# A change to a kernel

A Trainium2 kernel in Tile. Each change is traced through the code before it is run; then its result is given, and at the end why.

## The inputs

From the reference program:

~~~python
D_MODEL = 1024
BATCH = 1
SEQ = 512
DEPTH = 1
DEC_BATCH = 8
DEC_SEQ = 4
PAST_LEN = 4096
PAGE_SIZE = 128
N_ATT_HEADS = 4
QK_DIM = 64
V_DIM = 2 * QK_DIM
ATT_WIDTH = N_ATT_HEADS * V_DIM
GMLP_WIDTH = D_MODEL - ATT_WIDTH
N_GMLP_GROUPS = 4
GMLP_GROUP_CH = GMLP_WIDTH // N_GMLP_GROUPS
GMLP_CHUNK = 128
MIX_WIDTH = ATT_WIDTH + GMLP_WIDTH
Q_COLS = N_ATT_HEADS * 2 * QK_DIM
IN_COLS = 2 * Q_COLS + ATT_WIDTH + 2 * GMLP_WIDTH
D_FF = 4 * D_MODEL
Q_BLOCK = 128
EPS = 1e-6
kernel_name = "hymba_diffattn_chunkgmlp_decode_step"
_first_inputs = setup_inputs
_narrow_inputs = setup_inputs
~~~

The reference program's inputs, by name, type and shape:

~~~text
x_prompt: float32 [1, 512, 1024]
x_sample: float32 [8, 4, 1024]
cache_k: float32 [1, 320, 128, 4, 2, 64]
cache_v: float32 [1, 320, 128, 4, 128]
page_table: int32 [8, 32]
norm_mix: float32 [1, 1024]
w_in: float32 [1, 1024, 2560]
q_gain: float32 [1, 64]
k_gain: float32 [1, 64]
lambda_q1: float32 [1, 64]
lambda_k1: float32 [1, 64]
lambda_q2: float32 [1, 64]
lambda_k2: float32 [1, 64]
subln_gain: float32 [1, 128]
gv_gain: float32 [1, 4, 128]
w_spatial: float32 [1, 4, 128, 128]
b_spatial: float32 [1, 4, 128]
w_out: float32 [1, 1024, 1024]
norm_ffn: float32 [1, 1024]
w_up: float32 [1, 1024, 4096]
w_down: float32 [1, 4096, 1024]
~~~

## The kernel

This version passes the check below. Parts that the changes do not touch are left out, as marked.

~~~python
from contextlib import ExitStack
import concourse.bass as bass
import concourse.tile as tile
from concourse import mybir
from concourse._compat import with_exitstack
from concourse.masks import make_identity
F32 = mybir.dt.float32
F32R = mybir.dt.float32r
I32 = mybir.dt.int32
ACTF = mybir.ActivationFunctionType
ALU = mybir.AluOpType
AX = mybir.AxisListType
D = 1024
TP = 512
TS = 32
T = TP + TS
H = 4
NB = 8
NCH = 64
EPS = 1e-6
SCALE = 0.125
LAM_INIT = 0.2
NEG = -1.0e30
G1 = 4
NG = 8
LAG = 10
VB = 8
KVP = None
RAWB = 2
NQZ = 1
@with_exitstack
def kernel_body(
    ctx: ExitStack,
    tc: tile.TileContext,
    x_prompt, x_sample, cache_k, cache_v, page_table, norm_mix, w_in,
# ... lines 36 to 38 left out
):
    nc = tc.nc
    V, A, PE, G, SP = nc.vector, nc.scalar, nc.tensor, nc.gpsimd, nc.sync
# ... lines 42 to 46 left out
    wo = w_out.rearrange("a (k p) c -> p (a k) c", p=128)
    wu = w_up.rearrange("a (k p) c -> p (a k) c", p=128)
    wd = w_down.rearrange("a (k p) c -> p (a k) c", p=128)
    yp = y_prompt.rearrange("b (n p) d -> p (b n) d", p=128)
    ys = y_sample.rearrange("b t d -> (b t) d")
    kp = k_prompt.rearrange("a b (n p) h c d -> p (a b n) (h c d)", p=128)
    vp = v_prompt.rearrange("a b (n p) h d -> p (a b n) (h d)", p=128)
    kso = k_sample.rearrange("a b t h c d -> (a b t) (h c d)")
    vso = v_sample.rearrange("a b t h d -> (a b t) (h d)")
    gso = gv_sample.rearrange("a b t w -> (a b t) w")
    const = ctx.enter_context(tc.tile_pool(name="const", bufs=1))
    big = ctx.enter_context(tc.tile_pool(name="big", bufs=1))
    smp = ctx.enter_context(tc.tile_pool(name="smp", bufs=1))
    tp = ctx.enter_context(tc.tile_pool(name="tp", bufs=5))
    zp = ctx.enter_context(tc.tile_pool(name="zp", bufs=4))
    sm = ctx.enter_context(tc.tile_pool(name="sm", bufs=12))
    wp = ctx.enter_context(tc.tile_pool(name="wp", bufs=3))
    kvp = ctx.enter_context(tc.tile_pool(name="kvp", bufs=1))
    psd = ctx.enter_context(tc.tile_pool(name="psd", bufs=4, space=bass.MemoryType.PSUM))
    psx = ctx.enter_context(tc.tile_pool(name="psx", bufs=1, space=bass.MemoryType.PSUM))
    ring = {"i": 0, "tags": ("d",)}
    def dt_():
        tags = ring["tags"]
        tag = tags[ring["i"] % len(tags)]
        ring["i"] += 1
        if tag == "d":
            return psd.tile([128, 512], F32, tag="d", name="d")
        return psx.tile([128, 512], F32, tag=tag, name=tag, bufs=2 if tag == "S" else 1)
    def tt_():
        return tp.tile([128, T], F32, tag="t", name="t")
    def zt_():
        return zp.tile([128, 256], F32, tag="z", name="z")
    def zn_():
        return zp.tile([128, 256], F32, tag="zn", name="zn", bufs=8)
    def st_():
        return sm.tile([128, 24], F32, tag="s", name="s")
    def mm(out, lhsT, rhs, start, stop):
        PE.matmul(out, lhsT=lhsT, rhs=rhs, start=start, stop=stop)
    def bc(ap, n, k):
        return ap.unsqueeze(1).to_broadcast([n, k, ap.shape[-1]])
    Thi = big.tile([128, 8, T], F32R, name="Thi")
    Tlo = big.tile([128, 8, T], F32R, name="Tlo")
    R = [big.tile([128, 4 * T], F32, tag=f"r{i}", name=f"r{i}") for i in range(4)]
# ... lines 90 to 98 left out
    idt = const.tile([128, 128], F32, name="idt")
    ones = const.tile([128, 128], F32, name="ones")
    causal = const.tile([128, 128], F32, name="causal")
    Rm = const.tile([128, 128], F32, name="Rm")
    Em = const.tile([128, 32], F32, name="Em")
    strip = const.tile([128, 2, 60], F32, name="strip")
    selb = [const.tile([128, 64], F32, name=f"selb{i}") for i in range(2)]
    mpb = const.tile([128, 4], F32, name="mpb")
    mh = const.tile([128, 4], F32, name="mh")
    maskn = const.tile([64, 32], F32, name="maskn")
    bdm = const.tile([32, 32], F32, name="bdm")
    pf = const.tile([128, 8], F32, name="pf")
    idxK = const.tile([128, NCH], I32, name="idxK")
    idxV = const.tile([128, NCH, 4], I32, name="idxV")
    gcol = const.tile([128, 32], F32, name="gcol")
    bhalf = const.tile([128, 4], F32, name="bhalf")
    wT = const.tile([128, 4, 128], F32, name="wT")
    wTs = const.tile([32, 4, 32], F32, name="wTs")
    bsr = const.tile([32, 20], F32, name="bsr")
    qg = const.tile([128, 64], F32, name="qg")
    kg = const.tile([128, 64], F32, name="kg")
    sg = const.tile([128, 128], F32, name="sg")
    gg = R[3][:, 0:512]
    ssb = [const.tile([128, 24], F32, name=f"ssb{i}") for i in range(2)]
    neglam = const.tile([128, 1], F32, name="neglam")
    lamsgn = const.tile([64, 1], F32, name="lamsgn")
    qz = [const.tile([128, 16, 32], F32, name=f"qz{i}") for i in range(NQZ)]
    spk = smp.tile([128, 8, 64], F32R, name="spk")
    qT4 = smp.tile([32, 16, 32], F32, name="qT4")
    qTs = smp.tile([128, 4, 32], F32, name="qTs")
    kTs = smp.tile([128, 4, 32], F32, name="kTs")
    mixs = smp.tile([32, 512], F32, name="mixs")
    gvs = smp.tile([32, 512], F32, tag="gvs", name="gvs")
    On = smp.tile([64, 512], F32, name="On")
    oacc = smp.tile([64, 512], F32, name="oacc")
    ml = smp.tile([64, 32], F32, name="ml")
    WL = []
    for c0 in (0, 256, 2048, 2304, 1536, 1792, 512, 768, 1024, 1280):
        for hf in range(2):
            WL.append(wi[:, 4 * hf:4 * hf + 4, c0:c0 + 256])
    def add_wo():
        for c0 in range(0, 1024, 256):
            for hf in range(2):
                WL.append(wo[:, 4 * hf:4 * hf + 4, c0:c0 + 256])
    def add_group(g):
        for pr in range(2):
            for hf in range(2):
                c0 = g * 512 + pr * 256
                WL.append(wu[:, 4 * hf:4 * hf + 4, c0:c0 + 256])
        for dp in range(4):
            WL.append(wd[:, 4 * g:4 * g + 4, dp * 256:dp * 256 + 256])
    add_wo()
    seq = []
    for g in range(G1):
        if g == G1 - 1:
            seq.append(("wos", 0))
            add_wo()
        seq.append(("prompt", g))
        add_group(g)
    ex = list(range(G1))
    for g in range(G1, NG):
        if ex:
            seq.append(("sample", ex[0]))
            add_group(ex.pop(0))
        seq.append(("joint", g))
        add_group(g)
    raws = {}
    cvt = {}
    st = {"raw": 0, "cv": 0, "use": 0}
    def w_issue():
        i = st["raw"]
        if i < len(WL):
            t = wp.tile([128, 4, 256], F32, tag="raw", name="raw", bufs=RAWB)
            SP.dma_start(out=t, in_=WL[i])
            raws[i] = t
            st["raw"] += 1
    def w_conv():
        i = st["cv"]
        if i < len(WL):
            raw = raws.pop(i)
            hi = wp.tile([128, 4, 256], F32R, tag="wh", name="wh")
            lo = wp.tile([128, 4, 256], F32R, tag="wl", name="wl")
            A.copy(out=hi, in_=raw)
            V.tensor_tensor(out=lo, in0=raw, in1=hi, op=ALU.subtract)
            cvt[i] = (hi, lo)
            st["cv"] += 1
            w_issue()
    def w_get():
        i = st["use"]
        st["use"] += 1
        return cvt.pop(i)
    pend = [[] for _ in range(8)]
    def later(fn, d=1):
        pend[d - 1].append(fn)
    def flush():
        todo = pend.pop(0)
        pend.append([])
        for fn in todo:
            fn()
    def rsqrt(x, eps):
        n, k = x.shape
        a, b = st_(), st_()
        y, t = a[:n, 0:k], b[:n, 0:k]
        yi = y.bitcast(I32)
        V.tensor_scalar(out=x, in0=x, scalar1=eps, scalar2=None, op0=ALU.add)
        V.tensor_scalar(out=yi, in0=x.bitcast(I32), scalar1=1, scalar2=None, op0=ALU.logical_shift_right)
        V.tensor_scalar(out=yi, in0=yi, scalar1=-1.0, scalar2=float(0x5F3759DF), op0=ALU.mult, op1=ALU.add)
        for i in range(3):
            V.tensor_tensor(out=t, in0=y, in1=y, op=ALU.mult)
            V.scalar_tensor_tensor(out=t, in0=t, scalar=-0.5, in1=x, op0=ALU.mult, op1=ALU.mult)
            V.scalar_tensor_tensor(out=x if i == 2 else y, in0=t, scalar=1.5, in1=y, op0=ALU.add, op1=ALU.mult)
    def rms_stat(src, n, ss, col):
        t = tt_()
        for k in range(2):
            A.activation(out=t[:n, 0:512], in_=src[:, 512 * k:512 * k + 512], func=ACTF.Square, scale=1.0 / 32.0,
                         accum_out=ss[:n, col + k:col + k + 1])
    def rms_scale(srcs, n):
        ss = st_()
        m = len(srcs)
        for i, src in enumerate(srcs):
            rms_stat(src, n, ss, 4 + 2 * i)
        sv = ss[:n, 4:4 + 2 * m].rearrange("p (m k) -> p m k", k=2)
        V.tensor_tensor(out=ss[:n, 0:m], in0=sv[:, :, 0], in1=sv[:, :, 1], op=ALU.add)
        rsqrt(ss[:n, 0:m], EPS)
        return ss
    def head_stat(ps, n, ss):
        zn = zn_()
        A.copy(out=zn[:n], in_=ps)
        sq = zt_()
        A.activation(out=sq[:n], in_=ps, func=ACTF.Square, scale=SCALE)
        V.tensor_reduce(out=ss, in_=sq[:n].rearrange("p (g d) -> p g d", g=4), axis=AX.X, op=ALU.add)
        return zn
    def head_norm(zn, n, ss, gain):
        zv = zn[:n].rearrange("p (g d) -> p g d", g=4)
        V.tensor_tensor(out=zv, in0=zv, in1=ss.unsqueeze(2).to_broadcast([n, 4, 64]), op=ALU.mult)
        if gain is not None:
            V.tensor_tensor(out=zv, in0=zv, in1=bc(gain[:n], n, 4), op=ALU.mult)
    def gelu2(ps, n):
        c = zt_()
        A.activation(out=c[:n], in_=ps, func=ACTF.Square)
        V.scalar_tensor_tensor(out=c[:n], in0=c[:n], scalar=1.0 / 0.044715, in1=ps, op0=ALU.add, op1=ALU.mult)
        A.activation(out=c[:n], in_=c[:n], func=ACTF.Tanh, scale=0.7978845608028654 * 0.044715)
        g2 = zn_()
        V.scalar_tensor_tensor(out=g2[:n], in0=c[:n], scalar=1.0, in1=ps, op0=ALU.add, op1=ALU.mult)
        return g2
    def gv_stat(ps, n, ss):
        g2 = gelu2(ps, n)
        sq = zt_()
        A.activation(out=sq[:n], in_=g2[:n], func=ACTF.Square, scale=128.0 ** -0.5)
        V.tensor_reduce(out=ss, in_=sq[:n].rearrange("p (g d) -> p g d", g=2), axis=AX.X, op=ALU.add)
        return g2
    def gv_norm(g2, n, ss, g0, dst):
        for j in range(2):
            cs = slice((g0 + j) * 128, (g0 + j) * 128 + 128)
            V.scalar_tensor_tensor(out=dst[:, cs], in0=g2[:n, j * 128:j * 128 + 128], scalar=ss[:, j:j + 1],
                                   in1=gg[:n, cs], op0=ALU.mult, op1=ALU.mult)
    def pack(psv, n):
        A.copy(out=spk[:, 0:n, 0:32], in_=psv)
        V.tensor_tensor(out=spk[:, 0:n, 32:64], in0=psv, in1=spk[:, 0:n, 0:32], op=ALU.subtract)
    def packed(hiw, low, kts, ps, first, last):
        for i, (a, b) in enumerate(kts):
            for w, rhs in enumerate((hiw, low)):
                mm(ps, spk[:, a, :], rhs[:, b, :], first and i == 0 and w == 0, last and i == len(kts) - 1 and w == 1)
    def combine(ps):
        zs = zn_()
        A.copy(out=zs[0:32], in_=ps[32:64, 0:256])
        V.tensor_tensor(out=zs[0:32], in0=ps[0:32, 0:256], in1=zs[0:32], op=ALU.add)
        return zs
    def setup():
        ptb = R[2].bitcast(I32)[:, 0:256].rearrange("p (n q) -> p n q", q=4)
        xs = smp.tile([32, 1024], F32, tag="xs", name="xs")
        gm = kvp.tile([128, 1024], F32, tag="pp", name="gm")
        xt = kvp.tile([128, 4, 1024], F32, tag="kt", name="xt")
# ... lines 272 to 275 left out
        SP.dma_start(out=gm, in_=norm_mix.to_broadcast([128, 1024]))
        w_issue()
        SP.dma_start(out=ptb, in_=page_table.rearrange("b l -> (b l)").unsqueeze(0).to_broadcast([128, 256]).rearrange("p (n q) -> p n q", q=4))
        w_issue()
        for t in range(4):
            SP.dma_start(out=xt[:, t, :], in_=xp[:, t, :])
            if t == 1 and RAWB > 2:
                w_issue()
        SP.dma_start(out=qg, in_=q_gain.to_broadcast([128, 64]))
# ... lines 285 to 296 left out
        F = R[2][:, 256:1152].rearrange("p (f m) -> p f m", f=7)
# ... lines 298 to 316 left out
        ps = dt_()
# ... lines 318 to 353 left out
        ps = dt_()
# ... lines 355 to 366 left out
        ps = dt_()
# ... lines 368 to 376 left out
        ps = dt_()
# ... lines 378 to 391 left out
    def gK(n):
        if n < NCH:
            t = kvp.tile([128, 2048], F32, tag="kraw", name="kraw", bufs=2)
            G.indirect_dma_start(out=t, out_offset=None, in_=ck,
                                 in_offset=bass.IndirectOffsetOnAxis(ap=idxK[:, n:n + 1], axis=0))
            kr[n] = t
    def gV(n):
        if n < NCH:
            for q in range(4):
                t = kvp.tile([128, 512], F32, tag="v", name="v", bufs=VB)
                G.indirect_dma_start(out=t, out_offset=None, in_=cv,
                                     in_offset=bass.IndirectOffsetOnAxis(ap=idxV[:, n, q:q + 1], axis=0))
                vr[n, q] = t
    def k_tr(n):
        m, jj = divmod(n, 2)
        if jj == 0:
            ktp[m] = kvp.tile([128, 2, 16, 4, 32], F32, tag="kt", name="kt")
        V.transpose(out=ktp[m][:, jj].rearrange("p f i s -> p i f s"),
                    in_=kr.pop(n).rearrange("p (i f d) -> p i f d", i=4, f=16))
        gK(n + 2)
    def qz_fill(b):
        t = qz[b % NQZ]
        for q in range(4):
            for c in range(2):
                V.tensor_copy(
                    out=t[32 * q:32 * q + 32].rearrange("p (h x e) m -> p h x e m", x=2, e=2)[:, :, c, :, 8 * q + 4 * c:8 * q + 4 * c + 4],
                    in_=qT4.rearrange("p (h x e) m -> p h x e m", x=2, e=2)[:, :, c, :, 4 * b:4 * b + 4])
    def scores(m):
        b, pj = divmod(m, 4)
        if pj == 0:
            qz_fill(b)
        if pj % 2 == 0:
            Sb[b, pj // 2] = psx.tile([128, 512], F32, tag="S", name="S", bufs=2)
        S = Sb[b, pj // 2]
        kt = ktp.pop(m)
        for s in range(4):
            for h in range(4):
                mm(S[32 * h:32 * h + 32, 256 * (pj % 2):256 * (pj % 2) + 256].rearrange("p (j x) -> p j x", j=2),
                   qz[b % NQZ][:, 4 * h + s, :], kt[:, :, 4 * h + s].rearrange("p j i s -> p j (i s)"), s == 0, s == 3)
    def sm1(b):
        a = st_()
        for k in range(2):
            V.tensor_reduce(out=a[:, k:k + 1], in_=Sb[b, k], axis=AX.X, op=ALU.max)
        V.tensor_tensor(out=a[:, 0:1], in0=a[:, 0:1], in1=a[:, 1:2], op=ALU.max)
        V.tensor_scalar(out=a[:, 4:8], in0=mpb, scalar1=a[:, 0:1], scalar2=None, op0=ALU.mult)
        aux[b] = a
    def sm2(b):
        a = aux.pop(b)
        ps = dt_()
        mm(ps[:, 0:4], Rm, a[:, 4:8], True, True)
        mc = smp.tile([128, 4], F32, tag="mc", name="mc", bufs=2)
        V.tensor_reduce(out=mc[:, 0:1], in_=ps[:, 0:4], axis=AX.X, op=ALU.max)
        V.tensor_scalar(out=mc[:, 1:2], in0=mc[:, 0:1], scalar1=-SCALE, scalar2=None, op0=ALU.mult)
        P = kvp.tile([128, 1024], F32, tag="pp", name="P")
        for k in range(2):
            A.activation(out=P[:, 512 * k:512 * k + 512], in_=Sb.pop((b, k)), func=ACTF.Exp, bias=mc[:, 1:2],
                         scale=SCALE, accum_out=mc[:, 2 + k:3 + k])
        V.tensor_tensor(out=mc[:, 2:3], in0=mc[:, 2:3], in1=mc[:, 3:4], op=ALU.add)
        lm = smp.tile([128, 8], F32, tag="lm", name="lm", bufs=2)
        V.tensor_scalar(out=lm[:, 0:4], in0=mh, scalar1=mc[:, 2:3], scalar2=None, op0=ALU.mult)
        V.tensor_scalar(out=lm[:, 4:8], in0=mh, scalar1=mc[:, 0:1], scalar2=0.25, op0=ALU.mult, op1=ALU.mult)
        Pt[b] = P
        aux[b] = lm
    def ptr(b, k):
        if k == 0:
            PTt[b] = kvp.tile([128, 8, 4, 4, 8], F32, tag="ptt", name="PT")
        ps = dt_()
# ... lines 459 to 462 left out
        for i in range(4):
            dst = PTt[b][:, 4 * k + i].rearrange("p q h x -> p h q x")
            if i % 2:
                A.copy(out=dst, in_=pv[:, i])
            else:
                V.tensor_copy(out=dst, in_=pv[:, i])
    def av(n):
        b, j = divmod(n, 8)
        if j == 0:
            Ob[b] = psx.tile([128, 512], F32, tag="O", name="O")
        for q in range(4):
            mm(Ob[b][32 * q:32 * q + 32, :], PTt[b][:, j, q].rearrange("p h x -> p (h x)"), vr.pop((n, q)), j == 0, j == 7)
        gV(n + 2)
    def fin1(b):
        om = tt_()
        V.tensor_tensor(out=om[:, 0:512].rearrange("p (h d) -> p h d", h=4),
                        in0=Ob.pop(b).rearrange("p (h d) -> p h d", h=4),
                        in1=mpb.unsqueeze(2).to_broadcast([128, 4, 128]), op=ALU.mult)
        aux["om", b] = om
        sel = selb[b % 2]
        V.tensor_copy(out=sel.rearrange("p (c m) -> p c m", c=2), in_=strip[:, :, 28 - 4 * b:60 - 4 * b])
    def fin2(b):
        om, lm = aux.pop(("om", b)), aux.pop(b)
        sel = selb[b % 2]
        ps = dt_()
        mm(ps[0:64, :], sel, om[:, 0:512], True, True)
        ps2 = dt_()
        mm(ps2[0:64, 0:8], sel, lm, True, True)
        if b == 0:
            V.tensor_copy(out=oacc, in_=ps[0:64, :])
            V.tensor_copy(out=ml[:, 0:8], in_=ps2[0:64, 0:8])
        else:
            V.tensor_tensor(out=oacc, in0=oacc, in1=ps[0:64, :], op=ALU.add)
            V.tensor_tensor(out=ml[:, 0:8], in0=ml[:, 0:8], in1=ps2[0:64, 0:8], op=ALU.add)
    micro = []
    for n in range(NCH + LAG + 1):
        a, c = [], []
        if n >= 2 and n % 2 == 0 and n <= NCH:
            a.append((scores, (n // 2 - 1,)))
            if n % 8 == 0:
                a.append((sm1, (n // 8 - 1,)))
        m = n - LAG
        if 0 <= m < NCH:
            a.append((av, (m,)))
            if m % 8 == 7:
                a.append((fin1, (m // 8,)))
                c.append((fin2, (m // 8,)))
        if n >= 8 and n % 8 == 1 and n < NCH + 8:
            a.append((ptr, ((n - 9) // 8, 0)))
            c.append((ptr, ((n - 9) // 8, 1)))
        if n < NCH:
            c.append((k_tr, (n,)))
        if n >= 8 and n % 8 == 0 and n <= NCH:
            c.append((sm2, (n // 8 - 1,)))
        d = 0.5 if (n < LAG or n >= NCH) else 1.0
        micro.append((d / 2, a))
        micro.append((d / 2, c))
    kv = {"i": 0, "t": 0.0, "on": False, "q": False}
    TAU = [5.0]
    def pump(dt):
        if not kv["on"]:
            return
        kv["t"] += dt
        while kv["i"] < len(micro) and kv["t"] >= micro[kv["i"]][0] * TAU[0]:
            w, fs = micro[kv["i"]]
            if not kv["q"] and any(f is scores for f, _ in fs):
                kv["t"] = w * TAU[0]
                break
            kv["t"] -= w * TAU[0]
            kv["i"] += 1
            with tc.high_priority(KVP):
                for f, args in fs:
                    f(*args)
    def x_tile(xt, gm, t):
        ss = rms_scale([xt[:, t, :]], 128)
        V.scalar_tensor_tensor(out=xt[:, t, :], in0=xt[:, t, :], scalar=ss[:, 0:1], in1=gm, op0=ALU.mult,
                               op1=ALU.mult)
        for hf in range(2):
            ps = dt_()
            for k in range(4):
                kk = 4 * hf + k
                PE.transpose(ps[:, 128 * k:128 * k + 128], xt[:, t, 128 * kk:128 * kk + 128], idt)
            split(ps.rearrange("p (k t) -> p k t", k=4), 4 * hf, t)
    def split(psv, k0, t):
        hi = Thi[:, k0:k0 + 4, 128 * t:128 * t + 128]
        A.copy(out=hi, in_=psv)
        V.tensor_tensor(out=Tlo[:, k0:k0 + 4, 128 * t:128 * t + 128], in0=psv, in1=hi, op=ALU.subtract)
    def optB(ps, t, hiw, low, half):
        tok = slice(128 * t, 128 * t + 128)
        for b in range(4):
            k = 4 * half + b
            mm(ps, Thi[:, k, tok], hiw[:, b, :], half == 0 and b == 0, False)
            mm(ps, Thi[:, k, tok], low[:, b, :], False, False)
            mm(ps, Tlo[:, k, tok], hiw[:, b, :], False, half == 1 and b == 3)
    def tr_pair(zn, n, dst, scale):
        ps = dt_()
        for j in range(2):
            PE.transpose(ps[:, 128 * j:128 * j + n], zn[:n, 128 * j:128 * j + 128], idt[:n, :n])
        psv = ps[:, 0:256].rearrange("p (j t) -> p j t", j=2)[:, :, 0:n]
        if scale is None:
            A.copy(out=dst, in_=psv)
        else:
            A.activation(out=dst, in_=psv, func=ACTF.Copy, scale=scale)
    def finish_piece(kind, p, ss, items):
        cols = slice(256 * p, 256 * p + 256)
        w = 4 if kind in "qk" else 2
        n = max(i[1] for i in items)
        def stat():
            rsqrt(ss[:n, 0:w * len(items)], EPS if kind in "qk" else 4.0 * EPS)
        def norm(i):
            z, n, t = items[i]
            sc = ss[:n, w * i:w * i + w]
            if kind == "g":
                if t < 4:
                    gv_norm(z, n, sc, 2 * p, gv[:, t, :])
                else:
                    gv_norm(z, n, sc, 2 * p, gvs)
                    SP.dma_start(out=gso[:, cols], in_=gvs[:, cols])
                return
            gain = kg if kind == "k" else (qg if t == 4 else None)
            head_norm(z, n, sc, gain)
            if kind == "k":
                SP.dma_start(out=kp[:, t, cols] if t < 4 else kso[:, cols], in_=z[:n])
            if kind == "q" and t == 4:
                V.transpose(out=qT4[:, 8 * p:8 * p + 8, :], in_=z[0:32].rearrange("p (f d) -> p f d", f=8))
                kv["q"] = p == 1
        def tr(i):
            z, n, t = items[i]
            if kind == "g":
                return
            dst = (qT if kind == "q" else kT)[:, 2 * p:2 * p + 2, 128 * t:128 * t + 128] if t < 4 else \
                (qTs if kind == "q" else kTs)[:, 2 * p:2 * p + 2, :]
            tr_pair(z, n, dst, gcol[:, 20:21] if kind == "q" and t < 4 else None)
        later(stat)
        for i in range(len(items)):
            later(lambda i=i: norm(i), 1 + i // 2)
            later(lambda i=i: tr(i), 2 + i // 2)
    def post_u(g2, n, p, wts, src, bias, dst):
        ps = dt_()
        for j in range(2):
            g = 2 * p + j
            mm(ps[:n, 128 * j:128 * j + 128], wts[:, g, :], src[:, 128 * g:128 * g + 128], True, True)
        for j in range(2):
            g = 2 * p + j
            V.scalar_tensor_tensor(out=dst[:, 128 * g:128 * g + 128], in0=ps[:n, 128 * j:128 * j + 128],
                                   scalar=bias[:, g:g + 1], in1=g2[:n, 128 * j:128 * j + 128],
                                   op0=ALU.add, op1=ALU.mult)
    def post(kind, p, t, src, n, ss, items):
        cols = slice(256 * p, 256 * p + 256)
        if kind in "qk":
            i = len(items)
            items.append((head_stat(src, n, ss[:n, 4 * i:4 * i + 4]), n, t))
        elif kind == "g":
            i = len(items)
            items.append((gv_stat(src, n, ss[:n, 2 * i:2 * i + 2]), n, t))
        elif kind == "u":
            g2 = gelu2(src, n)
            if t < 4:
                later(lambda: post_u(g2, 128, p, wT, gv[:, t, :], bhalf, mix[:, t, :]))
            else:
                later(lambda: post_u(g2, 32, p, wTs, gvs, bsr[:, 16:20], mixs))
        elif t < 4:
            A.copy(out=vN[:, t, cols], in_=src)
            if p == 1:
                SP.dma_start(out=vp[:, t, :], in_=vN[:, t, :])
        else:
            vs = aux["vs"]
            V.tensor_copy(out=vs[:, cols], in_=src)
            SP.dma_start(out=vso[:, cols], in_=vs[:, cols])
    def in_proj(xt, gm, between):
        for pi in range(10):
            kind, p = "qgukv"[pi // 2], pi % 2
            if pi == 8:
                aux["vs"] = smp.tile([32, 512], F32, tag="gvs", name="vs")
            A_, B_ = w_get(), w_get()
# ... lines 638 to 675 left out
        for _ in range(5):
            flush()
    def new_tokens():
        vs = aux.pop("vs")
        ps = dt_()
        psv = ps[0:64, 0:128].rearrange("p (h s) -> p h s", h=4)
        for c in range(2):
            for h in range(4):
                mm(psv[32 * c:32 * c + 32, h, :], qTs[64 * c:64 * c + 64, h, :], kTs[64 * c:64 * c + 64, h, :], True, True)
        pn = tt_()
        pv = pn[0:64, 0:128].rearrange("p (h s) -> p h s", h=4)
        V.tensor_tensor(out=pv, in0=psv, in1=bc(maskn, 64, 4), op=ALU.add)
        V.tensor_reduce(out=ml[:, 8:12], in_=pv, axis=AX.X, op=ALU.max)
        V.tensor_tensor(out=pv, in0=pv, in1=ml[:, 8:12].unsqueeze(2).to_broadcast([64, 4, 32]), op=ALU.subtract)
        A.activation(out=pn[0:64, 0:128], in_=pn[0:64, 0:128], func=ACTF.Exp, scale=SCALE)
        V.tensor_reduce(out=ml[:, 12:16], in_=pv, axis=AX.X, op=ALU.add)
        yield 1.0
        ps = dt_()
        for h in range(4):
            PE.transpose(ps[0:32, 64 * h:64 * h + 64], pn[0:64, 32 * h:32 * h + 32], idt[0:64, 0:64])
        pT = zt_()
        A.copy(out=pT[0:32], in_=ps[0:32, 0:256])
        yield 0.5
        ps = dt_()
        for h in range(4):
            mm(ps[0:64, 128 * h:128 * h + 128], pT[0:32, 64 * h:64 * h + 64], vs[:, 128 * h:128 * h + 128], True, True)
        A.copy(out=On, in_=ps[0:64, :])
        yield 1.0
    def attn_a(i, h):
        nk = 128 * (i + 1)
        tok = slice(128 * i, 128 * i + 128)
        S = [dt_(), dt_()]
# ... lines 708 to 710 left out
        P = [tt_(), tt_()]
# ... lines 712 to 724 left out
    def attn_b(i, h):
        a = aux.pop(("a", i, h))
        ps = dt_()
        for s in range(i + 1):
            PE.transpose(ps[:, 128 * s:128 * s + 128], a[:, 128 * s:128 * s + 128], idt)
        at = tt_()
        A.copy(out=at[:, 0:128 * (i + 1)], in_=ps[:, 0:128 * (i + 1)])
        aux["at", i, h] = at
    def subln(o, n, done):
# ... lines 734 to 741 left out
        rsqrt(ss[:n, 0:4], EPS)
        def go():
            for h in range(4):
                hs = slice(128 * h, 128 * h + 128)
                V.scalar_tensor_tensor(out=cv_[:, hs], in0=cv_[:, hs], scalar=ss[:n, h:h + 1], in1=sg[:n],
                                       op0=ALU.mult, op1=ALU.mult)
            done(cat)
        later(go)
    def attn_c(i, h):
        at = aux.pop(("at", i, h))
        if h == 0:
            aux["oa"] = psx.tile([128, 512], F32, tag="oa", name="oa")
# ... lines 754 to 756 left out
        if h == 3:
            def go(cat):
                for k0, src in ((0, cat[:, 0:512]), (4, mix[:, i, :])):
                    ps = dt_()
                    for k in range(4):
                        PE.transpose(ps[:, 128 * k:128 * k + 128], src[:, 128 * k:128 * k + 128], idt)
                    split(ps.rearrange("p (k t) -> p k t", k=4), k0, i)
            subln(o, 128, lambda cat: later(lambda: go(cat)))
    def attention():
        units = [(i, h) for i in range(4) for h in range(4)]
        n = len(units)
        for s in range(n + 2):
            flush()
            cost = 0.0
            if s < n:
                attn_a(*units[s])
                cost += 0.43 * (units[s][0] + 1)
            if 0 <= s - 1 < n:
                attn_b(*units[s - 1])
                cost += 0.11 * (units[s - 1][0] + 1)
            if 0 <= s - 2 < n:
                attn_c(*units[s - 2])
                cost += 0.21 * (units[s - 2][0] + 1)
            yield cost
        for _ in range(3):
            flush()
    def out_proj():
        for i in range(2):
            t = big.tile([128, 4 * T], F32, tag=f"r{i}", name=f"h{i}")
            hN.extend([t[:, 0:1024], t[:, 1024:2048]])
        for p in range(4):
            A_, B_ = w_get(), w_get()
            for t in range(4):
                xr = zt_()
                SP.dma_start(out=xr, in_=xp[:, t, 256 * p:256 * p + 256])
                ps = dt_()[:, 0:256]
                optB(ps, t, *A_, 0)
                if t == 3:
                    w_conv()
                optB(ps, t, *B_, 1)
                if t == 3:
                    w_conv()
                V.tensor_tensor(out=hN[t][:, 256 * p:256 * p + 256], in0=ps, in1=xr, op=ALU.add)
                yield 2.6
        rb = tt_()
        ss = rms_scale(hN, 128)
        psr = dt_()
        for t in range(4):
            dg = zt_()
            V.tensor_scalar(out=dg[:, 0:128], in0=idt, scalar1=ss[:, t:t + 1], scalar2=None, op0=ALU.mult)
            mm(psr[:, 128 * t:128 * t + 128], ones, dg[:, 0:128], True, True)
        V.tensor_copy(out=rb[:, 0:512], in_=psr)
        yield 0.9
        for m in range(8):
            ps = dt_()
            for t in range(4):
                PE.transpose(ps[:, 128 * t:128 * t + 128], hN[t][:, 128 * m:128 * m + 128], idt)
            h_split(ps, m, rb, slice(0, 512), 512)
            yield 0.5
        for i in range(2):
            t = big.tile([128, 4 * T], F32R, tag=f"r{i}", name=f"a{i}")
            for o in (0, 2 * T):
                ahi.append(t[:, o:o + T])
                alo.append(t[:, o + T:o + 2 * T])
    def h_split(ps, m, rb, tok, n):
        A.copy(out=acc[m][:, tok], in_=ps[:, 0:n])
        tmp = tt_()
        V.scalar_tensor_tensor(out=tmp[:, 0:n], in0=ps[:, 0:n], scalar=gcol[:, 8 + m:9 + m], in1=rb[:, 0:n],
                               op0=ALU.mult, op1=ALU.mult)
        A.copy(out=Thi[:, m, tok], in_=tmp[:, 0:n])
        V.tensor_tensor(out=Tlo[:, m, tok], in0=tmp[:, 0:n], in1=Thi[:, m, tok], op=ALU.subtract)
    def ffn(g, joint, last):
        rng = [(0, 272), (272, 544)] if joint else [(0, 512)]
        n = T if joint else TP
        for pr in range(2):
            hp = [w_get(), w_get()]
            for f in range(2):
                ps = [dt_() for _ in rng]
                for half in range(2):
                    hiw, low = hp[half]
                    for b in range(4):
                        k = 4 * half + b
                        fc = slice(128 * f, 128 * f + 128)
                        for w, (st_w, mv) in enumerate(((hiw, Thi), (hiw, Tlo), (low, Thi))):
                            for q, (a, e) in enumerate(rng):
                                mm(ps[q][:, 0:e - a], st_w[:, b, fc], mv[:, k, a:e], k == 0 and w == 0, k == 7 and w == 2)
                    if f == 1:
                        w_conv()
                    if half == 0:
                        yield 2.8
                ff = 2 * pr + f
                r = tt_()
                for q, (a, e) in enumerate(rng):
                    A.activation(out=r[:, a:e], in_=ps[q][:, 0:e - a], func=ACTF.Relu)
                V.tensor_tensor(out=r[:, 0:n], in0=r[:, 0:n], in1=r[:, 0:n], op=ALU.mult)
                A.copy(out=ahi[ff][:, 0:n], in_=r[:, 0:n])
                V.tensor_tensor(out=alo[ff][:, 0:n], in0=r[:, 0:n], in1=ahi[ff][:, 0:n], op=ALU.subtract)
                yield 2.8
        for dp in range(4):
            hiw, low = w_get()
            ps = [[dt_() for _ in rng] for _ in range(2)]
            for ffs in ((0, 1, 2), (3,)):
                for d in range(2):
                    dc = slice(128 * d, 128 * d + 128)
                    for ff in ffs:
                        for w, (st_w, mv) in enumerate(((hiw, ahi), (hiw, alo), (low, ahi))):
                            for q, (a, e) in enumerate(rng):
                                mm(ps[d][q][:, 0:e - a], st_w[:, ff, dc], mv[ff][:, a:e], ff == 0 and w == 0, ff == 3 and w == 2)
            w_conv()
            for d in range(2):
                m = 2 * dp + d
                for q, (a, e) in enumerate(rng):
                    V.tensor_tensor(out=acc[m][:, a:e], in0=acc[m][:, a:e], in1=ps[d][q][:, 0:e - a], op=ALU.add)
            yield 5.6
            if last:
                flush()
                later(lambda dp=dp: finish(dp))
        if last:
            flush()
    def finish(dp):
        for t in range(4):
            ps = dt_()
            for d in range(2):
                PE.transpose(ps[:, 128 * d:128 * d + 128], acc[2 * dp + d][:, 128 * t:128 * t + 128], idt)
            z = zt_()
            if t % 2:
                A.copy(out=z, in_=ps[:, 0:256])
            else:
                V.tensor_copy(out=z, in_=ps[:, 0:256])
            SP.dma_start(out=yp[:, t, 256 * dp:256 * dp + 256], in_=z)
        ps = dt_()
        for d in range(2):
            PE.transpose(ps[0:32, 128 * d:128 * d + 128], acc[2 * dp + d][:, 512:544], idt)
        z = zt_()
        cols = slice(256 * dp, 256 * dp + 256)
        V.tensor_tensor(out=z[0:32], in0=ps[0:32, 0:256], in1=aux["ysum"][:, cols], op=ALU.add)
        SP.dma_start(out=ys[:, cols], in_=z[0:32])
    def ffn_sample(g, first):
        if first:
            aux["ysum"] = smp.tile([32, 1024], F32, tag="xs", name="ysum")
        ysum = aux["ysum"]
        ap_ = tp.tile([128, T], F32R, tag="t", name="ap")
        apk = ap_[:, 0:256].rearrange("p (f t) -> p f t", f=4)
        for pr in range(2):
            ps = dt_()[0:64, 0:256]
            for half in range(2):
                hiw, low = w_get()
                packed(hiw, low, [(4 * half + b, b) for b in range(4)], ps, half == 0, half == 1)
                w_conv()
            zs = combine(ps)
            V.tensor_scalar(out=zs[0:32], in0=zs[0:32], scalar1=0.0, scalar2=None, op0=ALU.max)
            V.tensor_tensor(out=zs[0:32], in0=zs[0:32], in1=zs[0:32], op=ALU.mult)
            def go(pr=pr, zs=zs):
                ps = dt_()
                for j in range(2):
                    PE.transpose(ps[:, 32 * j:32 * j + 32], zs[0:32, 128 * j:128 * j + 128], idt[:32, :32])
                psv = ps[:, 0:64].rearrange("p (j t) -> p j t", j=2)
                A.copy(out=apk[:, 2 * pr:2 * pr + 2, 0:32], in_=psv)
                V.tensor_tensor(out=apk[:, 2 * pr:2 * pr + 2, 32:64], in0=psv, in1=apk[:, 2 * pr:2 * pr + 2, 0:32],
                                op=ALU.subtract)
            yield 1.7
            go()
        for dp in range(4):
            hiw, low = w_get()
            ps = dt_()[0:64, 0:256]
            for ff in range(4):
                for w, rhs in enumerate((hiw, low)):
                    mm(ps, apk[:, ff, :], rhs[:, ff, :], ff == 0 and w == 0, ff == 3 and w == 1)
            w_conv()
            cols = slice(256 * dp, 256 * dp + 256)
            if first:
                V.tensor_copy(out=ysum[:, cols], in_=ps[0:32])
            else:
                V.tensor_tensor(out=ysum[:, cols], in0=ysum[:, cols], in1=ps[0:32], op=ALU.add)
            z = zt_()
            A.copy(out=z[0:32], in_=ps[32:64])
            V.tensor_tensor(out=ysum[:, cols], in0=ysum[:, cols], in1=z[0:32], op=ALU.add)
            yield 0.9
    def sample_merge():
        c = st_()
        w = smp.tile([64, 32], F32, name="w")
        mx = w[:, 0:4]
        V.tensor_tensor(out=mx, in0=ml[:, 4:8], in1=ml[:, 8:12], op=ALU.max)
        V.tensor_tensor(out=w[:, 4:8], in0=ml[:, 4:8], in1=mx, op=ALU.subtract)
        V.tensor_tensor(out=w[:, 8:12], in0=ml[:, 8:12], in1=mx, op=ALU.subtract)
        A.activation(out=w[:, 4:12], in_=w[:, 4:12], func=ACTF.Exp, scale=SCALE)
        V.tensor_tensor(out=w[:, 12:16], in0=w[:, 4:8], in1=ml[:, 0:4], op=ALU.mult)
        V.tensor_tensor(out=w[:, 16:20], in0=w[:, 8:12], in1=ml[:, 12:16], op=ALU.mult)
        V.tensor_tensor(out=w[:, 12:16], in0=w[:, 12:16], in1=w[:, 16:20], op=ALU.add)
        V.reciprocal(out=w[:, 12:16], in_=w[:, 12:16])
        V.tensor_scalar(out=w[:, 12:16], in0=w[:, 12:16], scalar1=lamsgn, scalar2=None, op0=ALU.mult)
        for k in range(2):
            V.tensor_tensor(out=w[:, 4 + 4 * k:8 + 4 * k], in0=w[:, 4 + 4 * k:8 + 4 * k], in1=w[:, 12:16], op=ALU.mult)
        for k, src in enumerate((oacc, On)):
            sv = src.rearrange("p (h d) -> p h d", h=4)
            V.tensor_tensor(out=sv, in0=sv, in1=w[:, 4 + 4 * k:8 + 4 * k].unsqueeze(2).to_broadcast([64, 4, 128]),
                            op=ALU.mult)
        V.tensor_tensor(out=oacc, in0=oacc, in1=On, op=ALU.add)
        t = tt_()
        A.copy(out=t[0:32, 0:512], in_=oacc[32:64])
        V.tensor_tensor(out=t[0:32, 0:512], in0=oacc[0:32], in1=t[0:32, 0:512], op=ALU.add)
        subln(t[0:32, 0:512], 32, cat_sample)
    def cat_sample(cat):
        ps = dt_()
        for k in range(8):
            src = cat[0:32, 128 * k:128 * k + 128] if k < 4 else mixs[:, 128 * k - 512:128 * k - 384]
            PE.transpose(ps[:, 32 * k:32 * k + 32], src, idt[:32, :32])
        pack(ps[:, 0:256].rearrange("p (k t) -> p k t", k=8), 8)
    def out_sample():
        xs = smp.tile([32, 1024], F32, tag="xs", name="hs")
        SP.dma_start(out=xs, in_=xs_d)
        for p in range(4):
            A_, B_ = w_get(), w_get()
            ps = dt_()[0:64, 0:256]
            packed(*A_, [(b, b) for b in range(4)], ps, True, False)
            w_conv()
            packed(*B_, [(4 + b, b) for b in range(4)], ps, False, True)
            w_conv()
            zs = combine(ps)
            cols = slice(256 * p, 256 * p + 256)
            V.tensor_tensor(out=xs[:, cols], in0=xs[:, cols], in1=zs[0:32], op=ALU.add)
            yield 1.7
        ss = rms_scale([xs], 32)
        def go():
            dg = zt_()
            V.tensor_scalar(out=dg[0:32, 0:32], in0=idt[0:32, 0:32], scalar1=ss[0:32, 0:1], scalar2=None, op0=ALU.mult)
            ps = dt_()
            mm(ps[:, 0:32], ones[0:32, :], dg[0:32, 0:32], True, True)
            rb = zt_()
            V.tensor_copy(out=rb[:, 0:32], in_=ps[:, 0:32])
            ps = dt_()
            for m in range(8):
                PE.transpose(ps[:, 32 * m:32 * m + 32], xs[:, 128 * m:128 * m + 128], idt[:32, :32])
            for m in range(8):
                h_split(ps[:, 32 * m:32 * m + 32], m, rb, slice(512, 544), 32)
            V.tensor_copy(out=spk[:, :, 0:32], in_=Thi[:, :, 512:544])
            V.tensor_copy(out=spk[:, :, 32:64], in_=Tlo[:, :, 512:544])
        later(go)
    def drive(gen):
        for cost in gen:
            pump(cost)
    if True:
        xt, gm, gsrc, lt, wsn = setup()
        w_conv()
        w_conv()
        drive(in_proj(xt, gm, lambda: setup2(gsrc, lt, wsn)))
        drive(new_tokens())
        drive(attention())
        drive(out_proj())
        nf = [0]
        for kind, g in seq:
            if kind == "prompt":
                gen = ffn(g, False, False)
                for i, cost in enumerate(gen):
                    pump(cost)
                    if i == 2:
                        flush()
            elif kind == "wos":
                while kv["i"] < len(micro):
                    pump(1.0)
                sample_merge()
                flush()
                drive(out_sample())
            elif kind == "sample":
                drive(ffn_sample(g, nf[0] == 0))
                nf[0] += 1
            else:
                drive(ffn(g, True, g == NG - 1))
_INS = ['x_prompt', 'x_sample', 'cache_k', 'cache_v', 'page_table', 'norm_mix', 'w_in', 'q_gain', 'k_gain',
        'lambda_q1', 'lambda_k1', 'lambda_q2', 'lambda_k2', 'subln_gain', 'gv_gain', 'w_spatial', 'b_spatial',
        'w_out', 'norm_ffn', 'w_up', 'w_down']
_OUTS = [((1, 512, 1024), 'float32'), ((8, 4, 1024), 'float32'), ((1, 1, 512, 4, 2, 64), 'float32'),
         ((1, 1, 512, 4, 128), 'float32'), ((1, 8, 4, 4, 2, 64), 'float32'), ((1, 8, 4, 4, 128), 'float32'),
         ((1, 8, 4, 512), 'float32')]
def kernel(**inputs):
    import numpy as _np
    import concourse.bacc as _bacc
    import concourse.tile as _tile
    from concourse import mybir as _mybir
    from concourse.bass_utils import run_bass_kernel_spmd as _run
    nc = _bacc.Bacc("TRN2", target_bir_lowering=False, num_devices=1)
    arrays, args = {}, []
    for name in _INS:
        a = _np.ascontiguousarray(inputs[name])
        arrays[f"in_{name}_dram"] = a
        args.append(nc.dram_tensor(f"in_{name}_dram", a.shape, _mybir.dt.from_np(a.dtype), kind="ExternalInput").ap())
    for i, (shape, dtype) in enumerate(_OUTS):
        dt = _mybir.dt.from_np(_np.dtype(dtype))
        args.append(nc.dram_tensor(f"out_{i}_dram", shape, dt, kind="ExternalOutput").ap())
    with _tile.TileContext(nc) as tc:
        kernel_body(tc, *args)
    r = _run(nc, [arrays], core_ids=[0])
    return tuple(r.results[0][f"out_{i}_dram"] for i in range(len(_OUTS)))
~~~

## The check

Each version is built for the chip and then run in the instruction-level simulator with its race detector on. The run must end, and the outputs must be finite and agree with the reference within bounds. A version can fail by a data race, a semaphore race, a deadlock, NaN or inf, wrong values, a read of memory that it has not written, or a refusal by the build. The simulator fills memory that was never written with NaN and refuses most reads of bytes that still belong to an earlier tile. Tile gives a tile its slot at its first write; tiles of one tag take their slots in the order in which the code first writes them, while other ready work may be reordered; a deadlock over slots is found when the kernel is built. The race detector takes semaphore waits and drains, with what follows from them, as order. Queue order serves between TensorE's matmuls and transposes, except in the row-tile case below; on another engine it does not order a compute instruction's write after an earlier compute instruction's read, whatever the distance. It also counts as data races, when nothing orders them, two engines on one PSUM bank and 32-partition quadrant, reads included; two matmuls from different row tiles of one tiling mode into one bank and quadrant; and two Pool instructions in which different Q7 cores both read or both write the same 16 partitions, the cores being counted from each operand's start partition. A wait on an engine's compute instruction covers its earlier compute instructions. Most reads of SBUF or PSUM bytes last written under another tensor's name are refused, padding included.

## Change 1, to the kernel above

~~~diff
--- before.py
+++ after.py
@@ -61,17 +61,23 @@
     zp = ctx.enter_context(tc.tile_pool(name="zp", bufs=4))
     sm = ctx.enter_context(tc.tile_pool(name="sm", bufs=12))
     wp = ctx.enter_context(tc.tile_pool(name="wp", bufs=3))
-    kvp = ctx.enter_context(tc.tile_pool(name="kvp", bufs=1))
+    phase1 = ExitStack()
+    ctx.callback(phase1.close)
+    kvp = phase1.enter_context(tc.tile_pool(name="kvp", bufs=1))
     psd = ctx.enter_context(tc.tile_pool(name="psd", bufs=4, space=bass.MemoryType.PSUM))
-    psx = ctx.enter_context(tc.tile_pool(name="psx", bufs=1, space=bass.MemoryType.PSUM))
-    ring = {"i": 0, "tags": ("d",)}
+    psx = phase1.enter_context(tc.tile_pool(name="psx", bufs=1, space=bass.MemoryType.PSUM))
+    pools = {"ps": [psd], "w": wp, "n": 0}
     def dt_():
-        tags = ring["tags"]
-        tag = tags[ring["i"] % len(tags)]
-        ring["i"] += 1
-        if tag == "d":
-            return psd.tile([128, 512], F32, tag="d", name="d")
-        return psx.tile([128, 512], F32, tag=tag, name=tag, bufs=2 if tag == "S" else 1)
+        pools["n"] += 1
+        return pools["ps"][pools["n"] % len(pools["ps"])].tile([128, 512], F32, tag="d", name="d")
+    def second_phase():
+        phase1.close()
+        pools["w"] = ctx.enter_context(tc.tile_pool(name="wp2", bufs=5))
+        pools["ps"].append(ctx.enter_context(tc.tile_pool(name="psd2", bufs=4, space=bass.MemoryType.PSUM)))
+        pools["rawb"] = 4
+        for _ in range(2):
+            w_issue()
+            w_conv()
     def tt_():
         return tp.tile([128, T], F32, tag="t", name="t")
     def zt_():
@@ -151,24 +157,28 @@
     seq = []
     for g in range(G1):
         if g == G1 - 1:
-            seq.append(("wos", 0))
+            seq.append(("wos", 0, None))
             add_wo()
-        seq.append(("prompt", g))
+        seq.append(("prompt", g, None))
         add_group(g)
-    ex = list(range(G1))
+    def group_pieces(g):
+        up = [[wu[:, 4 * hf:4 * hf + 4, g * 512 + pr * 256:g * 512 + pr * 256 + 256] for hf in range(2)] for pr in range(2)]
+        down = [[wd[:, 4 * g:4 * g + 4, dp * 256:dp * 256 + 256]] for dp in range(4)]
+        return up + down
     for g in range(G1, NG):
-        if ex:
-            seq.append(("sample", ex[0]))
-            add_group(ex.pop(0))
-        seq.append(("joint", g))
-        add_group(g)
+        sg_ = g - G1 if g - G1 < G1 else None
+        seq.append(("joint", g, sg_))
+        for n, a in enumerate(group_pieces(g)):
+            WL.extend(a)
+            if sg_ is not None:
+                WL.extend(group_pieces(sg_)[n])
     raws = {}
     cvt = {}
     st = {"raw": 0, "cv": 0, "use": 0}
     def w_issue():
         i = st["raw"]
         if i < len(WL):
-            t = wp.tile([128, 4, 256], F32, tag="raw", name="raw", bufs=RAWB)
+            t = pools["w"].tile([128, 4, 256], F32, tag="raw", name="raw", bufs=pools.get("rawb", RAWB))
             SP.dma_start(out=t, in_=WL[i])
             raws[i] = t
             st["raw"] += 1
@@ -176,8 +186,8 @@
         i = st["cv"]
         if i < len(WL):
             raw = raws.pop(i)
-            hi = wp.tile([128, 4, 256], F32R, tag="wh", name="wh")
-            lo = wp.tile([128, 4, 256], F32R, tag="wl", name="wl")
+            hi = pools["w"].tile([128, 4, 256], F32R, tag="wh", name="wh")
+            lo = pools["w"].tile([128, 4, 256], F32R, tag="wl", name="wl")
             A.copy(out=hi, in_=raw)
             V.tensor_tensor(out=lo, in0=raw, in1=hi, op=ALU.subtract)
             cvt[i] = (hi, lo)
@@ -530,7 +540,7 @@
                 break
             kv["t"] -= w * TAU[0]
             kv["i"] += 1
-            with tc.high_priority(KVP):
+            if True:
                 for f, args in fs:
                     f(*args)
     def x_tile(xt, gm, t):
@@ -825,7 +835,7 @@
                                op0=ALU.mult, op1=ALU.mult)
         A.copy(out=Thi[:, m, tok], in_=tmp[:, 0:n])
         V.tensor_tensor(out=Tlo[:, m, tok], in0=tmp[:, 0:n], in1=Thi[:, m, tok], op=ALU.subtract)
-    def ffn(g, joint, last):
+    def ffn(joint, last, small):
         rng = [(0, 272), (272, 544)] if joint else [(0, 512)]
         n = T if joint else TP
         for pr in range(2):
@@ -843,6 +853,7 @@
                     if f == 1:
                         w_conv()
                     if half == 0:
+                        flush()
                         yield 2.8
                 ff = 2 * pr + f
                 r = tt_()
@@ -852,6 +863,8 @@
                 A.copy(out=ahi[ff][:, 0:n], in_=r[:, 0:n])
                 V.tensor_tensor(out=alo[ff][:, 0:n], in0=r[:, 0:n], in1=ahi[ff][:, 0:n], op=ALU.subtract)
                 yield 2.8
+            if small is not None:
+                next(small)
         for dp in range(4):
             hiw, low = w_get()
             ps = [[dt_() for _ in rng] for _ in range(2)]
@@ -867,6 +880,8 @@
                 m = 2 * dp + d
                 for q, (a, e) in enumerate(rng):
                     V.tensor_tensor(out=acc[m][:, a:e], in0=acc[m][:, a:e], in1=ps[d][q][:, 0:e - a], op=ALU.add)
+            if small is not None:
+                next(small)
             yield 5.6
             if last:
                 flush()
@@ -891,7 +906,7 @@
         cols = slice(256 * dp, 256 * dp + 256)
         V.tensor_tensor(out=z[0:32], in0=ps[0:32, 0:256], in1=aux["ysum"][:, cols], op=ALU.add)
         SP.dma_start(out=ys[:, cols], in_=z[0:32])
-    def ffn_sample(g, first):
+    def ffn_sample(first):
         if first:
             aux["ysum"] = smp.tile([32, 1024], F32, tag="xs", name="ysum")
         ysum = aux["ysum"]
@@ -914,8 +929,8 @@
                 A.copy(out=apk[:, 2 * pr:2 * pr + 2, 0:32], in_=psv)
                 V.tensor_tensor(out=apk[:, 2 * pr:2 * pr + 2, 32:64], in0=psv, in1=apk[:, 2 * pr:2 * pr + 2, 0:32],
                                 op=ALU.subtract)
+            later(go)
             yield 1.7
-            go()
         for dp in range(4):
             hiw, low = w_get()
             ps = dt_()[0:64, 0:256]
@@ -1003,25 +1018,19 @@
         drive(new_tokens())
         drive(attention())
         drive(out_proj())
-        nf = [0]
-        for kind, g in seq:
+        for kind, g, small in seq:
             if kind == "prompt":
-                gen = ffn(g, False, False)
-                for i, cost in enumerate(gen):
-                    pump(cost)
-                    if i == 2:
-                        flush()
+                drive(ffn(False, False, None))
             elif kind == "wos":
                 while kv["i"] < len(micro):
                     pump(1.0)
                 sample_merge()
-                flush()
+                second_phase()
+                for _ in range(3):
+                    flush()
                 drive(out_sample())
-            elif kind == "sample":
-                drive(ffn_sample(g, nf[0] == 0))
-                nf[0] += 1
             else:
-                drive(ffn(g, True, g == NG - 1))
+                drive(ffn(True, g == NG - 1, ffn_sample(small == 0) if small is not None else None))
 _INS = ['x_prompt', 'x_sample', 'cache_k', 'cache_v', 'page_table', 'norm_mix', 'w_in', 'q_gain', 'k_gain',
         'lambda_q1', 'lambda_k1', 'lambda_q2', 'lambda_k2', 'subln_gain', 'gv_gain', 'w_spatial', 'b_spatial',
         'w_out', 'norm_ffn', 'w_up', 'w_down']
~~~

### Trace

1. The diff, in order.
 - Pools: `kvp` and `psx` move under `phase1`. `dt_` alternates over `pools["ps"]`. `second_phase` closes `phase1`, opens `wp2` (bufs 5) and `psd2` (4 banks), sets raw bufs to 4, and issues and converts two more weights.
 - `seq`/`WL`: entries become triples; joint groups interleave their pieces with a sample group's pieces.
 - `w_issue`/`w_conv`: tags raw, wh and wl come from `pools["w"]`.
 - `pump`: `tc.high_priority(KVP)` is dropped.
 - `ffn`: takes `small`, calls `flush()` after half 0, and calls `next(small)` after each `pr` and each `dp`.
 - `ffn_sample`: `go()` after the yield becomes `later(go)` before it. This touches `apk` in pool `tp`, tag "t".
 - Driver: `second_phase()`, three flushes, and the new calls.

2. Does the closing of pools respect stacking and space? SBUF pools open in the order const … wp, kvp, so `kvp` is the last one. In PSUM, `psx` follows `psd`. `phase1.close()` exits psx and then kvp, each at the top of its memory. PSUM holds psd 4 + S 2 + O 1 + oa 1 = 8 banks before, and 4 + 4 = 8 after. For SBUF per partition, `wp2` needs 4·4096 + 5·4096 + 5·4096 = 57,344 bytes. The printed `kvp` tags give kraw 2·8192 = 16,384, v 8·2048 = 16,384, kt 4096·4 = 16,384, pp 4,096 and ptt 1024·4 = 4,096, a sum of 57,344. The new pool fits exactly in the space given back.

3. Is anything from kvp or psx used after the close? `while kv["i"] < len(micro): pump(1.0)` emits every cache step first, `fin2` of b = 7 included, and `oacc`, `ml` and `On` live in `smp`. Attention's "oa" ends with its three flushes. The pending `subln` closure ends in `cat_sample`, which uses only `dt_`, `mixs` and `spk`. Part of `subln` is left out. The printed lines show no later use of the closed pools.

4. Weight ring across the switch. Before it, three weights are converted and two raws are outstanding in `wp`. First trip of the loop: issue (3 raws), convert the oldest (2), issue (3). Second trip: issue (4), convert (3), issue (4). Both old raws are now consumed and four raws sit in wp2's four slots. Five converted pairs are ahead, three in wp and two in wp2. In a later `ffn` pr, two pairs are held and three are ahead. They fill the five slots, so the `w_conv` after f == 1 half 0 takes the slot of `hp[0]`, whose last matmul was already written. The next, after half 1, takes the slot of `hp[1]`, whose last matmul was already written. No slot cycle arises.

5. Does the order of `WL` match the order of `w_get`? For joint g = 4: up pr 0 (2 pieces), sample up pr 0 (2), up pr 1 (2), sample up pr 1 (2), then down dp and sample down dp alternately. `ffn` gets two, then `next(small)` gets two; in the dp loop each side gets one. For g = 4..7, `sg_` is 0..3. The orders agree, and the gets of `out_sample` precede group 3 as in the list.

6. The `wos` flushes. `subln` queues its closure at d = 1. The first of the three flushes runs it, then `cat_sample` and `pack` into `spk`, before `out_sample` reads `spk`. The `go` that `out_sample` queues is run by the first half-0 flush of prompt group 3. It writes columns 512:544 of `Thi`/`Tlo`, while that group reads 0:512, and it fills `spk` before joint group 4. The open accumulation `ps` keeps its own tile while `go` draws two further `dt_` tiles. That ordering holds.

7. Is `apk` fully written before `dp` reads it? Run joint g = 4 with `small = ffn_sample(True)`; `last` is False.
 - pr 0: f = 0 and f = 1 each flush after half 0, with nothing of the sample queued. Then `next(small)` allocates `ap_`, computes `zs` for pr 0, executes `later(go)`, and stops at `yield 1.7`.
 - pr 1: the flush at f = 0 half 0 runs go(pr=0), writing `apk[:, 0:2, 0:32]` and `apk[:, 0:2, 32:64]`. The flush at f = 1 half 0 runs an empty list. After both f, `next(small)` resumes, computes `zs` for pr 1, queues go(pr=1), and yields.
 - dp 0: `w_get`, the matmuls, `w_conv`, the adds into `acc`, then `next(small)`. No `flush()` stands between the queueing and this call: the half-0 flush belongs to the pr loop, which is over, and the dp loop's `flush()` is under `if last:` and comes after `yield 5.6`. `drive` calls only `pump`, whose micro list is exhausted.
 - The generator therefore enters its dp loop and emits `mm(ps, apk[:, ff, :], rhs[:, ff, :], ...)` for ff = 0..3. Planes 2 and 3 of `apk`, elements 128:256 of the tile, have had no write under the name "ap".

8. Could another writer cover those elements? `ap_` is a fresh `tp` tile with tag "t", and only `go` writes `apk`. The old text ran `go()` right after the yield, ahead of the dp loop; the queue now defers it past its reader. go(pr=1) runs only at the first half-0 flush of joint group 5, after all four dp reads of group 4. Tile derives dependencies from the instructions as traced, so it cannot move the later write ahead of the earlier read. The tag's five slots have been reused many times, so these bytes hold an earlier tile's data, such as `r` or `tmp`.

9. Remaining places. Dropping the priority alters scheduling only, since the semaphores follow the traced accesses. With last g = 7, go(pr=1) would likewise run only after dp 0's reads, because the flush follows that `next(small)`. `finish(dp)` adds `ysum` columns completed by the preceding `next(small)`, so that part is sound.

10. Weighing. Pool stacking, space, ring slots and weight order all hold. One fault is certain on every schedule: in joint group 4 the sample down-projection reads planes 2 and 3 of `apk` before their only writer is emitted. The expected failure is a refused read of bytes unwritten under this tile, met before any wrong output could be compared.

Verdict before the run: it reads memory that it has not written, or goes out of bounds (chance of passing: 3 in 100).

### Result

The version read memory that it had not written, or went out of bounds.

~~~text
RuntimeError: Attempt to read data for sbuf tensor ap_7664 (id: 994) accessed memory that's potentially conflicting with
  - t_7326 (line 82, id: 964)
~~~

## Trying a fix

Step 7 found it. `ap_7664` is `ap_` of `ffn_sample`; `t_7326`, from line 82, `tt_`, is an earlier tag "t" tile whose bytes remain in planes 2 and 3. `later(go)` needs a `flush()` between the second `pr` and dp 0's `next(small)`.

~~~diff
--- before.py
+++ after.py
@@ -882,4 +882,5 @@
                     V.tensor_tensor(out=acc[m][:, a:e], in0=acc[m][:, a:e], in1=ps[d][q][:, 0:e - a], op=ALU.add)
             if small is not None:
+                flush()
                 next(small)
             yield 5.6
~~~

The flush of dp 0 emits go(pr=1) before the sample's first down matmul, so all four planes of `apk` are written; later ones find nothing queued unless `last`. There, `finish(dp)` moves ahead of the next `next(small)`, but its two `acc` tiles and its `ysum` columns are already complete. `go` draws one PSUM tile after the four accumulators' last reads. A race hidden behind the early stop remains the main risk. Chance of passing: 88 in 100.

The patched version passed the check.

The pass confirms that, in the simulator, `flush()` before `next(small)` closes the fault: the second `go` is emitted before dp 0's reads, and nothing else stopped the run. The patched version was not run on a chip. The change's deferral stays: go(pr=1) now runs at that flush, after the joint group's own dp 0 matmuls and before the sample's. In group 7 `finish(dp)` moves earlier, as forecast. The printed lines show no other place to mend.

## Why change 1 failed

The deciding rule is the check's: most reads of bytes last written under another tensor's name are refused, and this matmul's read was. Since `ap_` shares tag "t" with `tt_()`, its unwritten planes still belonged to an earlier tile. Before the change, the direct `go()` after `yield 1.7` came ahead of the sample's dp loop and protected these reads.

A chip would give wrong numbers: the code multiplies stale values into `ysum`, hence into `ys`.

The trace in hindsight. The trace's forecast was right. Steps 7 and 8 decided it and hold: the code has no flush between the second `later(go)` and dp 0's `next(small)`, and the result bears out the stale owner's tag. One phrase is too narrow: step 3 says that `cat_sample` uses only `dt_`, `mixs` and `spk`, but it also reads `idt` and `cat`, and the tile behind `cat` is made in left-out lines. The recount agrees: 57,344 bytes on both sides in step 2, four raws and five converted pairs after the two trips in step 4.

Steps 2 and 3 rest partly on left-out lines, which might hold further `kvp` tags or uses. The simulator was reached, so the build's doubts over space and slot deadlock are settled for this version. The failing run stopped before any race later in the program could show; the patched version ran to the end with the detector on and showed none. The group 7 case noted in step 9 is the same fault, and the patched version lacks it.

To carry over. When a direct call is replaced by a queued one, find the flush that runs it, and check on every trip, the last one included, that this flush comes before the first read of what the call writes.
